# A change to a kernel

A Trainium2 kernel in raw Bass for eight cores. Each change is traced through the code before it is run; then its result is given, and at the end why.

## The inputs

From the reference program:

~~~python
D_MODEL = 1024
BATCH = 1
SEQ = 1024
DEPTH = 1
N_META = 16
BLOCK_Q = 128
HEAD_DIM = 64
N_HEADS_DIFF = 8
DIFF_V_DIM = 2 * HEAD_DIM
D_QK_DIFF = 2 * N_HEADS_DIFF * HEAD_DIM
D_DIFF = N_HEADS_DIFF * DIFF_V_DIM
N_HEADS_SB = 16
D_SB = N_HEADS_SB * HEAD_DIM
D_FF = 4 * D_MODEL
ROPE_THETA = 10000.0
EPS = 1e-6
IN_SIZES = [D_QK_DIFF, D_QK_DIFF, D_DIFF, D_SB, D_SB, D_SB, D_MODEL, D_MODEL]
D_IN = sum(IN_SIZES)
kernel_name = "hybrid_diffattn_stickbreaking_gated"
_drawn_inputs = setup_inputs
def setup_inputs(seed: int = 0) -> dict:
    key = jax.random.key(seed)
    ks = jax.random.split(key, 16)
    nrm = jax.random.normal
    f32 = jnp.float32
    return {
        "x": nrm(ks[0], (BATCH, SEQ, D_MODEL), f32),
        "meta_tokens": nrm(ks[1], (N_META, D_MODEL), f32),
        "norm_mix_g": 1.0 + 0.02 * nrm(ks[2], (DEPTH, D_MODEL), f32),
        "w_in": nrm(ks[3], (DEPTH, D_MODEL, D_IN), f32) * D_MODEL ** -0.5,
        "lambda_q1": 0.1 * nrm(ks[4], (DEPTH, HEAD_DIM), f32),
        "lambda_k1": 0.1 * nrm(ks[5], (DEPTH, HEAD_DIM), f32),
        "lambda_q2": 0.1 * nrm(ks[6], (DEPTH, HEAD_DIM), f32),
        "lambda_k2": 0.1 * nrm(ks[7], (DEPTH, HEAD_DIM), f32),
        "subln_g": 1.0 + 0.02 * nrm(ks[8], (DEPTH, DIFF_V_DIM), f32),
        "w_out_a": nrm(ks[9], (DEPTH, D_DIFF, D_MODEL), f32) * D_DIFF ** -0.5,
        "w_out_b": nrm(ks[10], (DEPTH, D_SB, D_MODEL), f32) * D_SB ** -0.5,
        "w_out": nrm(ks[11], (DEPTH, D_MODEL, D_MODEL), f32) * D_MODEL ** -0.5,
        "norm_mlp_g": 1.0 + 0.02 * nrm(ks[12], (DEPTH, D_MODEL), f32),
        "w_up": nrm(ks[13], (DEPTH, D_MODEL, D_FF), f32) * D_MODEL ** -0.5,
        "w_down": nrm(ks[14], (DEPTH, D_FF, D_MODEL), f32) * D_FF ** -0.5,
        "norm_final_g": 1.0 + 0.02 * nrm(ks[15], (D_MODEL,), f32),
    }
def setup_inputs(seed=0):
    import zlib
    import numpy as np
    out = dict(_drawn_inputs(seed))
    spreads = {}
    factors = {'norm_mix_g': 3.14,
     'lambda_k1': 4.285,
     'lambda_q2': 4.548,
     'subln_g': 18.262,
     'norm_mlp_g': 10.147,
     'norm_final_g': 22.929}
    for name, (base, spread) in spreads.items():
        noise = np.random.default_rng([zlib.crc32(name.encode()), seed]).standard_normal(out[name].shape)
        drawn = base * np.exp(spread * noise) if base else spread * noise
        out[name] = __import__('jax').numpy.asarray(drawn.astype(out[name].dtype))
    for name, factor in factors.items():
        out[name] = (out[name] * factor).astype(out[name].dtype)
    return out
~~~

## The kernel

This version passes the check below. Parts that the changes do not touch are left out, as marked.

~~~python
from contextlib import ExitStack
import itertools
import math
import numpy as np
import concourse.bass as bass
from concourse import mybir
F32 = mybir.dt.float32
F32R = mybir.dt.float32r
ALU = mybir.AluOpType
ACT = mybir.ActivationFunctionType
AXX = mybir.AxisListType.X
CORES = 8
P = 128
BANK = 512
D = 1024
KT = D // P
META = 16
SEQ = 1024
L = META + SEQ
ROWS = SEQ // CORES
HD = 64
# ... lines 22 to 29 left out
KEY_TILES = SEQ // P + 1
TILE_GROUP = 3
GROUPS = KEY_TILES // TILE_GROUP
# ... lines 33 to 37 left out
FIRST_GATE = UNITS * UNIT_SLOTS
N_SLOTS = FIRST_GATE + GATE_PRODUCTS * GATE_SLOTS
RAW, RING = 3, 4
GATE_RAW = RAW + 2
# ... lines 42 to 46 left out
P_Q, P_KA, P_KB, P_V, PRODUCTS = 0, 1, 4, 7, 16
WIDE = 4 * BANK
RAW2, RING2 = 8, 4
HEADS = ("A0", "A1", "B0", "B1")
SCORE_BUF = {"A0": 0, "A1": 1, "B0": 2, "B1": 1}
REST_BUF = {"B0": 3, "B1": 4}
TURN_BUF = {"A": 0, "B0": 2, "B1": 1}
# ... lines 54 to 58 left out
LAST_VALUES = 13
# ... lines 60 to 108 left out
        for kind, what, g in items:
            yield UNITS, (n, 1), kind, UNITS - 1, what, g
ITEMS = list(pe_items())
TURN_NO = {(w, x, g): n for n, (_, _, k, w, x, g) in enumerate([i for i in ITEMS if i[2] == "turn"])}
PROB_NO = {k: n for n, k in enumerate([k for k in TURN_NO if k[1] != "q"])}
VALUE_NO = {(w, x, g): n for n, (_, _, k, w, x, g) in enumerate([i for i in ITEMS if i[2] == "values"])}
# ... lines 115 to 119 left out
def words(ap):
    return ap.bitcast(F32)
class Scratch:
# ... lines 123 to 131 left out
    def sb(self, name, shape, dt=F32):
        return self.ctx.enter_context(self.nc.sbuf_tensor(name, shape, dt))
    def sem(self, name):
        self.used.append(self.nc.alloc_semaphore(name))
        return self.used[-1]
    def sems(self, name, n):
        return [self.sem(f"{name}{i}") for i in range(n)]
def stage_attend(nc, ps, a, hn_hi, hn_lo, outs, o_ssum, o_gain, cos, sin, ident, wide_raw, wide_loaded):
    with Scratch(nc) as s:
        hq_hi, hq_lo = s.sb("hq_hi", [P, KT, ROWS], F32R), s.sb("hq_lo", [P, KT, ROWS], F32R)
        w_raw = s.sb("w_raw", [P, RAW, SLOT])
        w_hi, w_lo = s.sb("w_hi", [P, RING, SLOT], F32R), s.sb("w_lo", [P, RING, SLOT], F32R)
# ... lines 144 to 152 stand in the diff
        o_part = s.sb("o_part", [P, 2, P])
        q_raw, q_sin = (o_part[:, i, :].rearrange("p (h c) -> p h c", h=2) for i in range(2))
        ones = s.sb("ones", [P, 1])
        mx, neg_max, z_sum = s.sb("mx", [P, 2]), s.sb("neg_max", [P, 2]), s.sb("z_sum", [P, 2])
        z_inv, z_coef = s.sb("z_inv", [P, 2]), s.sb("z_coef", [P, 1])
        n_ssum, n_rstd = s.sb("n_ssum", [P, KEY_TILES + 1]), s.sb("n_rstd", [P, KEY_TILES + 1])
        minus_half = s.sb("minus_half", [P, 1])
        lam_in = s.sb("lam_in", [P, 4, HD])
        lam_s, neg_lam = s.sb("lam_s", [P, 8]), s.sb("neg_lam", [P, 1])
        x_loaded, g_loaded, squared = s.sems("x_loaded", KEY_TILES + 1), s.sem("g_loaded"), s.sem("squared")
        mean_eps, rooted = s.sem("mean_eps"), s.sem("rooted")
        scaled, n_turned = s.sem("scaled"), s.sem("n_turned")
        n_hi_done, n_lo_done = s.sem("n_hi_done"), s.sem("n_lo_done")
        ident_zeroed, ident_made, zeroed = s.sem("ident_zeroed"), s.sem("ident_made"), s.sem("zeroed")
        tables, q_tables, lam_loaded = s.sem("tables"), s.sem("q_tables"), s.sem("lam_loaded")
        lam_step, lam_exp = s.sem("lam_step"), s.sem("lam_exp")
        w_loaded = s.sems("w_loaded", GATE_RAW)
        w_hi_done, w_lo_done, w_used = s.sem("w_hi_done"), s.sem("w_lo_done"), s.sem("w_used")
        q_done, ka_done, kb_done, v_done = s.sem("q_done"), s.sem("ka_done"), s.sem("kb_done"), s.sem("v_done")
        q_copied, ka_copied = s.sem("q_copied"), s.sem("ka_copied")
        q_step, q_roped = s.sem("q_step"), s.sem("q_roped")
        swapped = s.sems("swapped", 2)
        sin_done, cos_done, ka_added = s.sem("sin_done"), s.sem("cos_done"), s.sem("ka_added")
        ka_hi_done, ka_lo_done = s.sem("ka_hi_done"), s.sem("ka_lo_done")
        kb_hi_done, kb_lo_done = s.sem("kb_hi_done"), s.sem("kb_lo_done")
        v_hi_done, v_lo_done = s.sem("v_hi_done"), s.sem("v_lo_done")
        scored, masked, maxed, shifted = s.sem("scored"), s.sem("masked"), s.sem("maxed"), s.sem("shifted")
        exped, z_inverted, z_coefed, mixed = s.sem("exped"), s.sem("z_inverted"), s.sem("z_coefed"), s.sem("mixed")
# ... lines 181 to 186 stand in the diff
        norm_tiles = ["meta"] + list(range(SEQ // P)) + ["q"]
        x_bufs = [mask[:, 0:D], att[:, 0, 0:D], att[:, 1, 0:D], att[:, 2, 0:D], att[:, 3, 0:D], outs[:, 0, :], outs[:, 1, :],
                  cos[:, 0:D], sin[:, 0:D], att[:, 4, 0:D]]
        gain = rope[:, :, :].rearrange("p a c -> p (a c)")[:, 0:D]
        junk = s.sb("junk", [P, D])
        def norm_place(t):
            return (0, ROWS) if t == "q" else (0, META) if t == "meta" else (META + t * P, P)
        def normed(n, low, half):
# ... lines 195 to 197 left out
        def product_no(u, p):
            return PRODUCT_NO[u, p]
        def slot_no(u, i):
            return UNIT_SLOTS * u + (i if u else FIRST_SLOTS[i])
        def raw(n):
            at, before = (n % RAW, 0) if n < FIRST_GATE else ((n - FIRST_GATE) % GATE_RAW, FIRST_GATE)
            count = (n - before) // (GATE_RAW if before else RAW) + 1 + (before // RAW if at < RAW else 0)
            place = w_raw[:, at, :] if at < RAW else (rope[:, :, :].rearrange("p a c -> p (a c)"), mask)[at - RAW][:, 0:SLOT]
            return place, w_loaded[at], 16 * count
        def slot_used(n):
            if n >= FIRST_GATE:
                g, i = divmod(n - FIRST_GATE, GATE_SLOTS)
                return (gate_done, g + 1) if i == GATE_SLOTS - 1 else (w_used, 2 * UNITS + (GATE_SLOTS - 1) * g + i + 1)
            u, i = divmod(n, UNIT_SLOTS)
            if u == 0:
# ... lines 213 to 220 stand in the diff
            return w_lo[:, slot % RING, k * n:(k + 1) * n]
        with nc.Block() as block:
            @block.sync
            def _(sp):
# ... lines 225 to 277 left out
            def _(pe):
                def turn_tokens(n):
                    m = norm_place(norm_tiles[n])[1]
                    pe.wait_ge(scaled, n + 1)
                    for half in range(2):
                        if n >= 2:
                            pe.wait_ge(n_lo_done, 2 * (n - 2) + half + 1)
                        for x in range(4):
                            kt = half * 4 + x
                            mm = pe.transpose(ps[:, N_BANKS[n % 2][half], x * P:x * P + m],
                                              x_bufs[n][0:m, kt * P:(kt + 1) * P], ident[0:m, 0:m])
                        mm.then_inc(n_turned, 1)
                def wait_bank(u, p):
                    no = product_no(u, p) - 3
# ... lines 292 to 304 left out
                def queries(u, half):
# ... lines 306 to 308 left out
                    for k in range(4 * half, 4 * half + 4):
# ... lines 310 to 312 left out
                        mm = pe.matmul(out, x_hi, hi(slot, k % 4, 2 * P), start=False, stop=(k == KT - 1))
                    mm.then_inc(q_done if half else w_used, 1)
                def gate_slot(n):
# ... lines 316 to 320 left out
                    for j in range(2):
# ... lines 322 to 325 left out
                        mm = pe.matmul(out, x_hi, hi(slot, j, BANK), start=False, stop=(k == KT - 1))
                    mm.then_inc(gate_done if i == GATE_SLOTS - 1 else w_used, 1)
                def keys(u, b, c, half):
# ... lines 329 to 333 left out
                    for k in range(4 * half, 4 * half + 4):
# ... lines 335 to 337 left out
                        mm = pe.matmul(out, hi(slot, k, P), x_hi, start=False, stop=(k == KT - 1))
                    if half:
                        mm.then_inc((ka_done, kb_done)[b], 1)
                def values(u, t, half):
# ... lines 342 to 346 left out
                    for k in range(4 * half, 4 * half + 4):
# ... lines 348 to 350 left out
                        mm = pe.matmul(out, x_hi, hi(slot, k % 4, 2 * P), start=False, stop=(k == KT - 1))
# ... lines 352 to 370 left out
                def scores(u, head):
                    b, h = HEADS.index(head) // 2, HEADS.index(head) % 2
                    no = len(HEADS) * u + HEADS.index(head)
# ... lines 374 to 386 left out
                def turn(u, what, g):
                    no = TURN_NO[u, what, g]
                    if no:
                        pe.wait_ge(t_lo_done, no)
                    if what == "q":
                        pe.wait_ge(q_roped, u + 1)
                        for n in range(len(HEADS)):
                            mm = pe.transpose(ps[:, T_BANK, n * P:(n + 1) * P], q_twice[:, n, :, :].rearrange("p x c -> p (x c)"), ident[:, :])
                        mm.then_inc(turned, 1)
# ... lines 396 to 398 left out
                    elif g == 0:
                        pe.wait_ge(taken, 2 * u + (1 if what == "B0" else 2))
                    for x in range(TILE_GROUP):
                        k0 = key_col(g * TILE_GROUP + x)
                        mm = pe.transpose(ps[:, T_BANK, x * P:(x + 1) * P], att[:, TURN_BUF[what], k0:k0 + P], ident[:, :])
                    mm.then_inc(turned, 1)
                def weigh(u, what, g):
                    ring = PROB_NO[u, what, g] % 2
                    pe.wait_ge(t_lo_done, TURN_NO[u, what, g] + 1)
                    if what == "A":
                        pe.wait_ge(v_lo_done, KEY_TILES * u + TILE_GROUP * (g + 1))
# ... lines 410 to 425 stand in the diff
                turn_tokens(1)
                for t in range(KEY_TILES):
                    pe.wait_ge(n_lo_done, 2 * (t + 1))
                    part(0, P_V + t, 0)
                    part(0, P_V + t, 1)
# ... lines 431 to 435 left out
                for u in range(UNITS + 1):
                    for p, half in itertools.product(range(PRODUCTS if u else P_V), range(2)):
# ... lines 438 to 441 left out
                        while item is not None and item[:2] == (u, (p, half)):
                            _, _, kind, unit, what, g = item
# ... lines 444 to 451 left out
            def _(act):
# ... lines 453 to 486 left out
                def copy_keys(u, c):
# ... lines 488 to 493 left out
                    act.activation(rope[:, j % 2, 0:n], ps[:, product_no(u, P_KA + c) % 3, 0:n], ACT.Copy).then_inc(ka_copied, 1)
                def keys_a_high(u, c):
# ... lines 496 to 500 left out
                    act.activation(k_stack[0][1][HD:P, k0:k0 + n], rope[HD:P, j % 2, 0:n], ACT.Copy).then_inc(ka_hi_done, 1)
                def keys_b_high(u, c):
# ... lines 503 to 506 left out
                    bank = ps[:, product_no(u, P_KB + c) % 3, 0:n]
                    act.activation(k_stack[1][0][0:HD, k0:k0 + n], bank[0:HD, :], ACT.Copy)
                    act.activation(k_stack[1][1][HD:P, k0:k0 + n], bank[HD:P, :], ACT.Copy).then_inc(kb_hi_done, 1)
                def values_high(u, t):
                    m = META if t == 0 else P
                    act.wait_ge(v_done, KEY_TILES * u + t + 1)
                    if u:
# ... lines 514 to 520 stand in the diff
                    if what == "q":
                        if u:
                            act.wait_ge(scored, 3 * len(HEADS) * u)
                        act.activation(qt_hi[:, :], ps[:, T_BANK, :], ACT.Copy).then_inc(t_hi_done, 1)
                        return
# ... lines 526 to 532 stand in the diff
                                   accum_out=z_sum[:, h:h + 1]).then_inc(exped, 1)
                def sigmoids(u, head):
                    z, rest = SCORE_BUF[head], REST_BUF[head]
                    act.wait_ge(masked, 3 * (len(HEADS) * u + HEADS.index(head) + 1))
                    if head == "B1" and u:
                        act.wait_ge(taken, 2 * u)
# ... lines 539 to 551 stand in the diff
                    values_high(u, 5)
                    sigmoids(u, "B0")
                    values_high(u, 6)
                    turned_high(u, "A", 0)
                    values_high(u, 7)
                    turned_high(u, "A", 1)
                    sigmoids(u, "B1")
                    values_high(u, 8)
                def out_square(u):
                    act.wait_ge(o_summed, u + 1)
                    act.activation(o_part[:, 0, :], outs[:, 0, u * P:(u + 1) * P], ACT.Square, accum_out=o_ssum[:, u:u + 1]).then_inc(o_squared, 1)
# ... lines 563 to 607 left out
                turned_high(0, "A", 1)
                keys_a_high(1, 2)
                turned_high(0, "A", 2)
                keys_b_high(1, 1)
                turned_high(0, "B0", 0)
                keys_b_high(1, 2)
                turned_high(0, "B0", 1)
                split(slot_no(2, S_Q))
# ... lines 616 to 627 stand in the diff
                values_phase(1)
                for u in range(2, UNITS):
                    w, first = u - 1, UNIT_SLOTS * u
                    turned_high(w, "A", 2)
# ... lines 632 to 644 left out
                    split(first + UNIT_SLOTS)
                    keys_a_high(u, 1)
                    turned_high(w, "B1", 0)
# ... lines 648 to 653 stand in the diff
                    split(first + UNIT_SLOTS + 1)
# ... lines 655 to 660 stand in the diff
                    out_square(w)
                    values_phase(u)
                w, first = UNITS - 1, FIRST_GATE
                turned_high(w, "A", 2)
                split(first + 2)
                split(first + 3)
                for n in range(N_SLOTS - FIRST_GATE):
                    for kind, what, group in GATE_ITEMS.get(n, []):
# ... lines 669 to 676 stand in the diff
            @block.vector
            def _(dve):
                def scale(n):
                    m = norm_place(norm_tiles[n])[1]
                    dve.wait_ge(rooted, n + 1)
                    dve.scalar_tensor_tensor(out=x_bufs[n][0:m, :], in0=x_bufs[n][0:m, :], scalar=n_rstd[0:m, n:n + 1],
                                             in1=gain[0:m, :], op0=ALU.mult, op1=ALU.mult).then_inc(scaled, 1)
                def tokens_low(n):
                    m = norm_place(norm_tiles[n])[1]
                    for half in range(2):
                        dve.wait_ge(n_hi_done, 2 * n + half + 1)
                        dve.tensor_tensor(normed(n, 1, half),
                                          ps[:, N_BANKS[n % 2][half], :].rearrange("p (k c) -> p k c", c=P)[:, :, 0:m],
                                          normed(n, 0, half), ALU.subtract).then_inc(n_lo_done, 1)
                def split(n):
# ... lines 692 to 694 left out
                    dve.tensor_tensor(w_lo[:, n % RING, :], raw(n)[0], w_hi[:, n % RING, :], ALU.subtract).then_inc(w_lo_done, 1)
# ... lines 696 to 699 left out
                def add_sin(u, c):
# ... lines 701 to 703 left out
                    dve.tensor_tensor(rope[:, j % 2, 0:n], rope[:, j % 2, 0:n], rope[:, 2 + j % 2, 0:n], ALU.add).then_inc(ka_added, 1)
                def stack_low(b, src, k0, n):
                    for h in range(2):
                        own, other = slice(h * HD, (h + 1) * HD), slice((1 - h) * HD, (2 - h) * HD)
                        stack = k_stack[b][h]
                        last = dve.tensor_tensor(stack[other, k0:k0 + n], src[own, :], stack[own, k0:k0 + n], ALU.subtract)
# ... lines 710 to 714 left out
                def keys_b_low(u, c):
                    j, (k0, n) = 3 * u + c, K_CHUNKS[c]
                    dve.wait_ge(kb_hi_done, j + 1)
                    stack_low(1, ps[:, product_no(u, P_KB + c) % 3, 0:n], k0, n).then_inc(kb_lo_done, 1)
# ... lines 719 to 725 stand in the diff
                    if what == "q":
# ... lines 727 to 733 stand in the diff
                    if u and head == "A1":
                        dve.wait_ge(turned, TURN_NO[u - 1, "B1", GROUPS - 1] + 1)
                    if u and head == "A0":
                        dve.wait_ge(taken, 2 * u)
                    if u and head == "B0":
                        dve.wait_ge(turned, TURN_NO[u - 1, "B0", GROUPS - 1] + 1)
                    if head == "B1":
                        dve.wait_ge(mixed, u + 1)
                    for c, (k0, n) in enumerate(K_CHUNKS):
                        dve.wait_ge(scored, 3 * no + c + 1)
                        dve.scalar_tensor_tensor(out=att[:, buf, k0:k0 + n], in0=ps[:, S_BANKS[c], 0:n], scalar=SCALE,
                                                 in1=mask[:, strict + k0:strict + k0 + n], op0=ALU.mult, op1=ALU.add).then_inc(masked, 1)
                def row_max(u, h):
                    dve.wait_ge(masked, 3 * (len(HEADS) * u + h + 1))
                    dve.reduce_max(mx[:, h:h + 1], att[:, h, :], AXX).then_inc(maxed, 1)
                    dve.wait_ge(maxed, 2 * u + h + 1)
                    dve.tensor_scalar(neg_max[:, h:h + 1], mx[:, h:h + 1], -1.0, None, ALU.mult).then_inc(shifted, 1)
                def mix(u):
                    dve.wait_ge(exped, 2 * u + 2)
                    dve.reciprocal(z_inv[:, :], z_sum[:, :]).then_inc(z_inverted, 1)
                    dve.wait_ge(z_inverted, u + 1)
                    dve.tensor_scalar(z_coef[:, :], z_inv[:, 1:2], z_sum[:, 0:1], neg_lam[:, 0:1], ALU.mult, ALU.mult).then_inc(z_coefed, 1)
                    dve.wait_ge(z_coefed, u + 1)
                    dve.scalar_tensor_tensor(out=att[:, 0, :], in0=att[:, 1, :], scalar=z_coef[:, 0:1], in1=att[:, 0, :],
                                             op0=ALU.mult, op1=ALU.add).then_inc(mixed, 1)
                def scan(u, head):
                    no = 2 * u + (0 if head == "B0" else 1)
                    dve.wait_ge(split_b, 2 * no + 2)
                    r = att[:, REST_BUF[head], :][:, ::-1]
# ... lines 763 to 772 stand in the diff
                    values_low(u, 2)
                    values_low(u, 3)
# ... lines 775 to 781 left out
                    turned_low(u, "A", 0)
                    values_low(u, 7)
# ... lines 784 to 790 stand in the diff
                    scale(n)
                    if n:
# ... lines 793 to 798 left out
                for t in (KEY_TILES - 2, KEY_TILES - 1):
# ... lines 800 to 803 left out
                for n in range(2):
                    dve.tensor_tensor(lam_in[:, 2 * n, :], lam_in[:, 2 * n, :], lam_in[:, 2 * n + 1, :], ALU.mult).then_inc(lam_step, 1)
                    dve.wait_ge(lam_step, 2 * n + 1)
                    dve.reduce_sum(lam_s[:, n:n + 1], lam_in[:, 2 * n, :], AXX).then_inc(lam_step, 1)
                dve.wait_ge(lam_exp, 1)
                dve.tensor_scalar(lam_s[:, 4:5], lam_s[:, 2:3], LAM_INIT, None, ALU.add).then_inc(lam_step, 1)
# ... lines 810 to 854 left out
                turned_low(0, "A", 2)
# ... lines 856 to 859 left out
                keys_b_low(1, 2)
                turned_low(0, "B0", 1)
# ... lines 862 to 875 stand in the diff
                    turned_low(w, "A", 2)
                    split(first + S_KA)
# ... lines 878 to 892 left out
                    keys_a_low(u, 1)
                    turned_low(w, "B1", 0)
# ... lines 895 to 901 stand in the diff
                    split(first + UNIT_SLOTS + 1)
                    add_mask(u, "A0")
# ... lines 904 to 924 stand in the diff
                    m = norm_place(norm_tiles[n])[1]
                    pool.wait_ge(squared, n + 1)
                    pool.tensor_scalar(n_ssum[0:m, n:n + 1], n_ssum[0:m, n:n + 1], 1.0 / D, EPS, ALU.mult, ALU.add).then_inc(mean_eps, 1)
                    pool.wait_ge(mean_eps, n + 1)
                    pool.tensor_tensor(n_rstd[0:m, n:n + 1], n_ssum[0:m, n:n + 1], minus_half[0:m, :], ALU.pow).then_inc(rooted, 1)
                def rotate_queries(u):
# ... lines 931 to 933 left out
                    pool.tensor_tensor(q_twice[:, 0:2, 0, :], q_raw, cos_q[:, :].unsqueeze(1).broadcast_to([P, 2, HD]), ALU.mult).then_inc(q_step, 1)
                    for x in range(2):
                        pool.tensor_tensor(t2[:, :, x, :], q2[:, :, 1 - x, :], s2[:, x, :].unsqueeze(1).broadcast_to([P, 2, HD // 2]),
                                           ALU.mult).then_inc(q_step, 1)
                    pool.wait_ge(q_step, 3 * u + 3)
                    pool.tensor_tensor(q_twice[:, 0:2, 1, :], q_twice[:, 0:2, 0, :], q_sin, ALU.add)
                    pool.tensor_tensor(q_twice[:, 0:2, 0, :], q_twice[:, 0:2, 0, :], q_sin, ALU.add).then_inc(q_roped, 1)
# ... lines 941 to 975 left out
def stage_finish(nc, ps, a, outs, o_ssum, o_gain, gates, ident, wide_raw, w_loaded, out, stored):
    FC = D_FF // BANK
    def halves(x, g):
# ... lines 979 to 985 stand in the diff
    for f in range(1, FC):
        steps += halves("up", f) if f > 1 else []
        steps += [("half", "dn", f - 1, 0)] + turn_of("r", f) + [("half", "dn", f - 1, 1)]
    steps += halves("dn", FC - 1)
    turn_no = {t[1:3]: n for n, t in enumerate([t for t in steps if t[0] == "turn"])}
    using = [t[1:] for t in steps if t[0] == "half"]
    slot_of = {t: n for n, t in enumerate(using)}
    product_no = {t[:2]: n for n, t in enumerate([t for t in using if t[0] != "dn" and t[2] == 0])}
    N = len(using)
    ROWS_OF = {"ub": "ob", "ua": "oa", "wo": "m", "up": "hm"}
    T_BANKS, D_BANKS = (4, 5), (6, 7)
    with Scratch(nc) as s:
        w_hi, w_lo = s.sb("f_hi", [P, RING2, WIDE], F32R), s.sb("f_lo", [P, RING2, WIDE], F32R)
        x_rows, gain, last_gain = s.sb("f_x", [P, D]), s.sb("f_gain", [P, D]), s.sb("f_last_gain", [P, D])
        o_mean, o_root, o_rstd = s.sb("f_o_mean", [P, UNITS]), s.sb("f_o_root", [P, UNITS]), s.sb("f_o_rstd", [P, UNITS])
        merged = s.sb("f_merged", [P, D])
        y = merged
        ssum, rstd = s.sb("f_ssum", [P, 2]), s.sb("f_rstd", [P, 2])
        relu, r = s.sb("f_relu", [P, 2, BANK]), s.sb("f_r", [P, 2, BANK])
        gated = r[:, 0, :]
        wide = {x: [s.sb(f"f_{x}t{i}", [P, n * P], F32R) for i in range(2)] for x, n in (("oa", KT), ("ob", KT), ("r", KT))}
        wide["m"], wide["hm"] = wide["ob"], wide["oa"]
        w_hi_done, w_lo_done, w_used = s.sem("f_w_hi_done"), s.sem("f_w_lo_done"), s.sem("f_w_used")
# ... lines 1009 to 1020 stand in the diff
                return []
            first = at
            while steps[first][0] == "turn":
                first -= 1
            return [slot_of[steps[first][1:]] + RING2]
        for x, g, i in using:
            last = x != "dn" and i == 1
            count += not last
            slot_used.append((done, product_no[x, g] + 1) if last else (w_used, count))
# ... lines 1030 to 1035 left out
        def turned_rows(x, g, i):
            c = g % 2 * BANK
            return wide[x][i][:, c:c + BANK]
        with nc.Block() as block:
            @block.sync
            def _(sp):
# ... lines 1042 to 1055 left out
            def _(pe):
                def turn(x, g):
                    no = turn_no[x, g]
# ... lines 1059 to 1066 left out
                    elif x == "r":
                        pe.wait_ge(emptied, product_no["up", g] + 1)
                    src = r[:, g % 2, :] if x == "r" else source[x][:, g * BANK:(g + 1) * BANK]
                    for i in range(4):
                        mm = pe.transpose(ps[:, T_BANKS[no % 2], i * P:(i + 1) * P], src[:, i * P:(i + 1) * P], ident[:, :])
                    mm.then_inc(turned, 1)
                def half(x, g, i):
                    slot = slot_of[x, g, i]
                    ring = slot % RING2
                    if x == "dn":
                        bank, rows, tiles = ps[:, D_BANKS[i], :], "r", g
                        first, last = g == 0, g == FC - 1
                    else:
                        bank, rows, tiles = ps[:, product_no[x, g] % 4, :], ROWS_OF[x], i
# ... lines 1081 to 1087 stand in the diff
                    pe.wait_ge(*split_done(slot))
                    x_hi, x_lo = turned_rows(rows, tiles, 0), turned_rows(rows, tiles, 1)
                    for k in range(4):
                        kc, wc = slice(k * P, (k + 1) * P), slice(k * BANK, (k + 1) * BANK)
                        pe.matmul(bank, x_hi[:, kc], w_lo[:, ring, wc], start=(first and k == 0), stop=False)
                        pe.matmul(bank, x_lo[:, kc], w_hi[:, ring, wc], start=False, stop=False)
                        mm = pe.matmul(bank, x_hi[:, kc], w_hi[:, ring, wc], start=False, stop=(last and k == 3))
                    mm.then_inc(slot_used[slot][0], 1)
# ... lines 1096 to 1101 left out
            def _(act):
# ... lines 1103 to 1109 left out
                def high(x, g):
                    no, dst = turn_no[x, g], turned_rows(x, g, 0)
                    act.wait_ge(turned, no + 1)
                    if x == "m":
                        act.wait_ge(done, product_no["ub", 1] + 1)
                    if x == "hm":
                        act.wait_ge(done, product_no["ua", 1] + 1)
                    if x == "r" and g >= 2:
                        act.wait_ge(*slot_used[slot_of["dn", g - 2, 1]])
                    if x == "oa":
                        act.activation(dst, ps[:, T_BANKS[no % 2], :], ACT.Copy, scale=o_gain[:, 0:1]).then_inc(hi_done, 1)
                    else:
                        act.activation(dst, ps[:, T_BANKS[no % 2], :], ACT.Copy).then_inc(hi_done, 1)
                def row_norm(n):
                    act.wait_ge(added, 2 * n + 2)
                    junk = ps[:, 6 - 6 * n:8 - 6 * n, :].rearrange("p b c -> p (b c)")
                    if n:
                        act.wait_ge(emptied, len(product_no))
                    act.activation(junk, x_rows[:, :], ACT.Square, accum_out=ssum[:, n:n + 1]).then_inc(squared, 1)
                    act.wait_ge(meaned, n + 1)
                    act.activation(rstd[:, n:n + 1], ssum[:, n:n + 1], ACT.Sqrt).then_inc(rooted, 1)
                def rectify(f):
                    no = product_no["up", f]
                    act.wait_ge(done, no + 1)
# ... lines 1134 to 1149 stand in the diff
                        high(x, g)
                    elif x == "up" and i == 1:
                        rectify(g)
                    for n in splits_behind(at):
# ... lines 1154 to 1156 left out
            def _(dve):
                def split(n):
# ... lines 1159 to 1161 left out
                    dve.tensor_tensor(low_part(n), wide_raw(n), high_part(n), ALU.subtract).then_inc(w_lo_done, 1)
                def low(x, g):
                    no, dst, hi = turn_no[x, g], turned_rows(x, g, 1), turned_rows(x, g, 0)
                    dve.wait_ge(hi_done, no + 1)
                    if x == "oa":
                        dve.scalar_tensor_tensor(out=dst, in0=ps[:, T_BANKS[no % 2], :], scalar=o_gain[:, 0:1], in1=hi,
                                                 op0=ALU.mult, op1=ALU.subtract).then_inc(lo_done, 1)
                    else:
                        dve.tensor_tensor(dst, ps[:, T_BANKS[no % 2], :], hi, ALU.subtract).then_inc(lo_done, 1)
                def empty(x, g):
                    no = product_no[x, g]
# ... lines 1173 to 1182 left out
                    elif x == "wo":
                        if g == 0:
                            dve.wait_ge(x_loaded, 16)
                        dve.tensor_tensor(x_rows[:, c], bank, x_rows[:, c], ALU.add).then_inc(emptied, 1)
                        dve.wait_ge(emptied, no + 1)
                        dve.sem_inc(added, 1)
                    else:
# ... lines 1190 to 1192 left out
                        dve.scalar_tensor_tensor(out=r[:, g % 2, :], in0=bank, scalar=0.0, in1=relu[:, g % 2, :],
                                                 op0=ALU.max, op1=ALU.mult).then_inc(emptied, 1)
                def row_rstd(n):
                    dve.wait_ge(squared, n + 1)
                    dve.tensor_scalar(ssum[:, n:n + 1], ssum[:, n:n + 1], 1.0 / D, EPS, ALU.mult, ALU.add).then_inc(meaned, 1)
                    dve.wait_ge(rooted, n + 1)
                    dve.reciprocal(rstd[:, n:n + 1], rstd[:, n:n + 1]).then_inc(inverted, 1)
                    dve.wait_ge(inverted, n + 1)
                def row_scale(n, row_gain, c):
# ... lines 1202 to 1209 stand in the diff
                dve.wait_ge(o_inverted, 1)
                oa = outs[:, 0, :].rearrange("p (h c) -> p h c", c=P)
                dve.tensor_tensor(oa, oa, o_rstd[:, :].unsqueeze(2).broadcast_to([P, UNITS, P]), ALU.mult).then_inc(o_normed, 1)
# ... lines 1213 to 1220 stand in the diff
                            row_rstd(0)
                            row_scale(0, gain, slice(0, D))
                        low(x, g)
                    elif x != "dn" and i == 1:
                        empty(x, g)
                    for n in splits_behind(at):
                        split(n)
                for half in range(2):
# ... lines 1229 to 1231 left out
                    dve.tensor_tensor(x_rows[:, c], ps[:, D_BANKS[half], :], x_rows[:, c], ALU.add).then_inc(added, 1)
# ... lines 1233 to 1235 left out
def build(nc, a, out):
    with ExitStack() as keep:
        ps = keep.enter_context(nc.psum_tensor("banks", [P, 8, BANK], F32))
        ident = keep.enter_context(nc.sbuf_tensor("ident", [P, P], F32))
# ... lines 1240 to 1242 left out
        outs = keep.enter_context(nc.sbuf_tensor("outs", [P, 2, D], F32))
# ... lines 1244 to 1262 left out
        both = w[:, :, [qa, qb], u].reshape(2, 4, P, 2 * P)
        slots += [both[i].transpose(1, 0, 2).reshape(P, SLOT) for i in range(2)]
        slots += [w[:, :, k, u].transpose(1, 0, 2).reshape(P, SLOT) for k in (ka, kb)]
        both = w[:, :, [va, vb], u].reshape(2, 4, P, 2 * P)
# ... lines 1267 to 1313 left out
~~~

## The check

Each version is built for the chip and then run in the instruction-level simulator with its race detector on. The run must end, and the outputs must be finite and agree with the reference within bounds. A version can fail by a data race, a semaphore race, a deadlock, NaN or inf, wrong values, a read of memory that it has not written, or a refusal by the build. The simulator fills memory that was never written with NaN and refuses most reads of bytes that still belong to an earlier tile.

## Change 1, to the kernel above

~~~diff
--- before.py
+++ after.py
@@ -144,9 +144,9 @@
         k_stack = [[s.sb(f"k_stack{b}{h}", [P, L], F32R) for h in range(2)] for b in range(2)]
         rope = s.sb("rope", [P, 4, K_CHUNKS[0][1]])
         mask = s.sb("mask", [P, L + 1])
-        v = s.sb("v", [P, KEY_TILES, 2, 2, P], F32R)
+        v = s.sb("v", [P, KEY_TILES, 4, 2, HD], F32R)
         att = s.sb("att", [P, 5, L])
-        at_hi, at_lo = s.sb("at_hi", [P, 2, TILE_GROUP * P], F32R), s.sb("at_lo", [P, 2, TILE_GROUP * P], F32R)
+        at = s.sb("at", [P, 2, 2, TILE_GROUP * P], F32R)
         q_twice = s.sb("q_twice", [P, 4, 2, HD])
         cos_q, sin_q = s.sb("cos_q", [P, HD]), s.sb("sin_q", [P, HD])
         qt_hi, qt_lo = s.sb("qt_hi", [P, 4 * P], F32R), s.sb("qt_lo", [P, 4 * P], F32R)
@@ -181,6 +181,7 @@
         split_b, scanned, taken = s.sem("split_b"), s.sem("scanned"), s.sem("taken")
         turned, t_hi_done, t_lo_done = s.sem("turned"), s.sem("t_hi_done"), s.sem("t_lo_done")
         valued, o_parted, o_summed, o_squared = s.sem("valued"), s.sem("o_parted"), s.sem("o_summed"), s.sem("o_squared")
+        b_folded, b_shifted, b_summed = s.sem("b_folded"), s.sem("b_shifted"), s.sem("b_summed")
         gate_done, gate_copied = s.sem("gate_done"), s.sem("gate_copied")
         S_BANKS, T_BANK, O_BANK = (4, 5, 6), 3, 7
         N_BANKS = ((6, 7), (4, 5))
@@ -213,8 +214,10 @@
                 i = FIRST_ORDER[i]
             return {S_Q: (w_used, 2 * u + 1 if u else 2), S_Q + 1: (q_done, u + 1), S_KA: (ka_done, 3 * u + 3), S_KB: (kb_done, 3 * u + 3),
                     S_V: (w_used, 2 * u + 2 if u else 1), S_V + 1: (v_done, KEY_TILES * (u + 1))}[i]
-        def b_sums(x):
-            return ps[:, O_BANK, 2 * P:4 * P].rearrange("p (h x c) -> p h x c", h=2, x=2)[:, :, x, :]
+        def head_a(x):
+            return ps[:, O_BANK, 0:2 * P].rearrange("p (h x c) -> p h x c", h=2, x=2)[:, :, x, :]
+        def fold_place(h):
+            return junk[:, (2 * h) * P:(2 * h + 1) * P], junk[0:HD, (2 * h + 1) * P:(2 * h + 2) * P]
         def hi(slot, k, n):
             return w_hi[:, slot % RING, k * n:(k + 1) * n]
         def lo(slot, k, n):
@@ -410,16 +413,18 @@
                     if what == "A" and g == 0:
                         if u:
                             pe.wait_ge(o_summed, u)
+                    if what != "A" and g == 0 and (u or what == "B1"):
+                        pe.wait_ge(b_folded, 2 * u + int(what[1]))
                     for x in range(TILE_GROUP):
-                        t = g * TILE_GROUP + x
+                        t, q = g * TILE_GROUP + x, slice(x * P, (x + 1) * P)
                         if what == "A":
-                            out, val = ps[:, O_BANK, 0:2 * P], v[:, t, 0, :, :].rearrange("p x c -> p (x c)")
+                            out, val = ps[:, O_BANK, 0:2 * P], v[:, t, 0:2, :, :].rearrange("p h x c -> p (h x c)")
+                            pe.matmul(out, at[:, ring, 1, q], val, start=(t == 0), stop=False)
+                            mm = pe.matmul(out, at[:, ring, 0, q], val, start=False, stop=(t == KEY_TILES - 1))
                         else:
-                            h = int(what[1])
-                            out = ps[:, O_BANK, (2 + h) * P:(3 + h) * P].rearrange("p (x c) -> p x c", c=HD)
-                            val = v[:, t, 1, :, h * HD:(h + 1) * HD]
-                        pe.matmul(out, at_lo[:, ring, x * P:(x + 1) * P], val, start=(t == 0), stop=False)
-                        mm = pe.matmul(out, at_hi[:, ring, x * P:(x + 1) * P], val, start=False, stop=(t == KEY_TILES - 1))
+                            out = ps[:, O_BANK, 2 * P:4 * P].rearrange("p (x c) -> p x c", x=2)
+                            val = v[:, t, 2 + int(what[1]), :, :].rearrange("p x c -> p (x c)")
+                            mm = pe.matmul(out, val, at[:, ring, :, q], start=(t == 0), stop=(t == KEY_TILES - 1))
                     mm.then_inc(valued, 1)
                 pe.wait_ge(ident_made, 1)
                 turn_tokens(0)
@@ -514,7 +519,7 @@
                         act.wait_ge(valued, 3 * GROUPS * u - GROUPS + 1 + t // TILE_GROUP)
                     else:
                         act.wait_ge(zeroed, 3)
-                    act.activation(v[0:m, t, :, 0, :], ps[0:m, product_no(u, P_V + t) % 3, 0:2 * P].rearrange("p (b c) -> p b c", c=P),
+                    act.activation(v[0:m, t, :, 0, :], ps[0:m, product_no(u, P_V + t) % 3, 0:2 * P].rearrange("p (b c) -> p b c", c=HD),
                                    ACT.Copy).then_inc(v_hi_done, 1)
                 def turned_high(u, what, g):
                     act.wait_ge(turned, TURN_NO[u, what, g] + 1)
@@ -526,7 +531,7 @@
                     no = PROB_NO[u, what, g]
                     if no >= 2:
                         act.wait_ge(valued, no - 1)
-                    act.activation(at_hi[:, no % 2, :], ps[:, T_BANK, 0:TILE_GROUP * P], ACT.Copy).then_inc(t_hi_done, 1)
+                    act.activation(at[:, no % 2, 0, :], ps[:, T_BANK, 0:TILE_GROUP * P], ACT.Copy).then_inc(t_hi_done, 1)
                 def exp(u, h):
                     act.wait_ge(shifted, 2 * u + h + 1)
                     act.activation(att[:, h, :], att[:, h, :], ACT.Exp, bias=neg_max[:, h:h + 1],
@@ -539,13 +544,18 @@
                     act.activation(att[:, rest, :], att[:, z, :], ACT.Sigmoid, scale=-1.0).then_inc(split_b, 1)
                     act.wait_ge(split_b, 4 * u + (1 if head == "B0" else 3))
                     act.activation(att[:, z, :], att[:, z, :], ACT.Sigmoid).then_inc(split_b, 1)
+                def shift_b(u, h):
+                    whole, low = fold_place(h)
+                    act.wait_ge(b_folded, 2 * u + h + 1)
+                    if u:
+                        act.wait_ge(b_summed, 2 * (u - 1) + h + 1)
+                    act.activation(low, whole[HD:P, :], ACT.Copy).then_inc(b_shifted, 1)
                 def out_part(u):
-                    act.wait_ge(valued, 3 * GROUPS * (u + 1))
+                    act.wait_ge(b_folded, 2 * u + 2)
                     act.wait_ge(q_roped, min(u + 2, UNITS))
                     if u:
                         act.wait_ge(o_summed, u)
-                    act.activation(o_part[:, 0, :], ps[:, O_BANK, P:2 * P], ACT.Copy, scale=z_inv[:, 0:1])
-                    act.activation(o_part[:, 1, :].rearrange("p (h c) -> p h c", c=HD), b_sums(1), ACT.Copy).then_inc(o_parted, 1)
+                    act.activation(o_part[:, 0, :].rearrange("p (h c) -> p h c", c=HD), head_a(1), ACT.Copy, scale=z_inv[:, 0:1]).then_inc(o_parted, 1)
                 def values_phase(u):
                     exp(u, 1)
                     values_high(u, 4)
@@ -616,12 +626,14 @@
                 turned_high(0, "B0", 2)
                 turned_high(0, "B1", 0)
                 turned_high(0, "B1", 1)
+                shift_b(0, 0)
                 values_high(1, 0)
                 values_high(1, 1)
                 turned_high(0, "B1", 2)
                 split(slot_no(2, S_Q + 1))
                 values_high(1, 2)
                 out_part(0)
+                shift_b(0, 1)
                 exp(1, 0)
                 values_high(1, 3)
                 out_square(0)
@@ -648,6 +660,7 @@
                     keys_b_high(u, 0)
                     keys_a_high(u, 2)
                     keys_b_high(u, 1)
+                    shift_b(w, 0)
                     turned_high(w, "B1", 1)
                     keys_b_high(u, 2)
                     turned_high(w, "B1", 2)
@@ -655,6 +668,7 @@
                     values_high(u, 0)
                     values_high(u, 1)
                     out_part(w)
+                    shift_b(w, 1)
                     exp(u, 0)
                     values_high(u, 2)
                     values_high(u, 3)
@@ -669,8 +683,12 @@
                         if kind == "turn":
                             turned_high(w, what, group)
                     split(first + n + RING)
+                    if n == 8:
+                        shift_b(w, 0)
                     if n == LAST_VALUES:
                         out_part(w)
+                    if n == LAST_VALUES + 1:
+                        shift_b(w, 1)
                     if n % GATE_SLOTS == GATE_SLOTS - 1:
                         open_gates(n // GATE_SLOTS)
                 out_square(w)
@@ -719,7 +737,7 @@
                 def values_low(u, t):
                     m = META if t == 0 else P
                     dve.wait_ge(v_hi_done, KEY_TILES * u + t + 1)
-                    dve.tensor_tensor(v[0:m, t, :, 1, :], ps[0:m, product_no(u, P_V + t) % 3, 0:2 * P].rearrange("p (b c) -> p b c", c=P),
+                    dve.tensor_tensor(v[0:m, t, :, 1, :], ps[0:m, product_no(u, P_V + t) % 3, 0:2 * P].rearrange("p (b c) -> p b c", c=HD),
                                       v[0:m, t, :, 0, :], ALU.subtract).then_inc(v_lo_done, 1)
                 def turned_low(u, what, g):
                     dve.wait_ge(t_hi_done, TURN_NO[u, what, g] + 1)
@@ -727,7 +745,7 @@
                         dve.tensor_tensor(qt_lo[:, :], ps[:, T_BANK, :], qt_hi[:, :], ALU.subtract).then_inc(t_lo_done, 1)
                         return
                     ring = PROB_NO[u, what, g] % 2
-                    dve.tensor_tensor(at_lo[:, ring, :], ps[:, T_BANK, 0:TILE_GROUP * P], at_hi[:, ring, :], ALU.subtract).then_inc(t_lo_done, 1)
+                    dve.tensor_tensor(at[:, ring, 1, :], ps[:, T_BANK, 0:TILE_GROUP * P], at[:, ring, 0, :], ALU.subtract).then_inc(t_lo_done, 1)
                 def add_mask(u, head):
                     no, strict = len(HEADS) * u + HEADS.index(head), int(head[0] == "B")
                     buf = SCORE_BUF[head]
@@ -763,10 +781,19 @@
                     dve.tensor_tensor_scan(r, r, ones[:, 0:1].broadcast_to([P, L]), 1.0, ALU.mult, ALU.mult).then_inc(scanned, 1)
                 def out_sum(u):
                     dve.wait_ge(o_parted, u + 1)
-                    dve.scalar_tensor_tensor(out=outs[:, 0, u * P:(u + 1) * P], in0=ps[:, O_BANK, 0:P], scalar=z_inv[:, 0:1], in1=o_part[:, 0, :],
-                                             op0=ALU.mult, op1=ALU.add)
-                    dve.tensor_tensor(outs[:, 1, u * P:(u + 1) * P].rearrange("p (h c) -> p h c", c=HD), b_sums(0),
-                                      o_part[:, 1, :].rearrange("p (h c) -> p h c", c=HD), ALU.add).then_inc(o_summed, 1)
+                    dve.scalar_tensor_tensor(out=outs[:, 0, u * P:(u + 1) * P].rearrange("p (h c) -> p h c", c=HD), in0=head_a(0), scalar=z_inv[:, 0:1],
+                                             in1=o_part[:, 0, :].rearrange("p (h c) -> p h c", c=HD), op0=ALU.mult, op1=ALU.add).then_inc(o_summed, 1)
+                def fold_b(u, h):
+                    whole, _ = fold_place(h)
+                    dve.wait_ge(valued, VALUE_NO[u, f"B{h}", GROUPS - 1] + 1)
+                    if u:
+                        dve.wait_ge(b_shifted, 2 * (u - 1) + h + 1)
+                        dve.wait_ge(b_summed, 2 * (u - 1) + h + 1)
+                    dve.tensor_reduce(whole, ps[:, O_BANK, 2 * P:4 * P].rearrange("p (x c) -> p c x", x=2), AXX, ALU.add).then_inc(b_folded, 1)
+                def sum_b(u, h):
+                    whole, low = fold_place(h)
+                    dve.wait_ge(b_shifted, 2 * u + h + 1)
+                    dve.tensor_tensor(outs[h * HD:(h + 1) * HD, 1, u * P:(u + 1) * P], whole[0:HD, :], low, ALU.add).then_inc(b_summed, 1)
                 def values_phase(u):
                     add_mask(u, "A1")
                     row_max(u, 1)
@@ -784,7 +811,7 @@
                     turned_low(u, "A", 1)
                     values_low(u, 8)
                 dve.memset(ones[:, :], 1.0).then_inc(zeroed, 1)
-                dve.memset(words(v[:, 0, :, :, :].rearrange("p b x c -> p (b x c)")), 0.0).then_inc(zeroed, 1)
+                dve.memset(words(v[:, 0, :, :, :].rearrange("p h x c -> p (h x c)")), 0.0).then_inc(zeroed, 1)
                 dve.memset(minus_half[:, :], -0.5).then_inc(zeroed, 1)
                 dve.wait_ge(g_loaded, 16)
                 for n in range(len(norm_tiles)):
@@ -862,14 +889,18 @@
                 split(slot_no(2, S_Q))
                 turned_low(0, "B0", 2)
                 turned_low(0, "B1", 0)
+                fold_b(0, 0)
                 turned_low(0, "B1", 1)
                 values_low(1, 0)
+                sum_b(0, 0)
                 add_mask(1, "A0")
                 turned_low(0, "B1", 2)
                 values_low(1, 1)
                 row_max(1, 0)
                 split(slot_no(2, S_Q + 1))
+                fold_b(0, 1)
                 out_sum(0)
+                sum_b(0, 1)
                 values_phase(1)
                 for u in range(2, UNITS):
                     w, first = u - 1, UNIT_SLOTS * u
@@ -895,7 +926,9 @@
                     add_sin(u, 2)
                     keys_b_low(u, 0)
                     keys_a_low(u, 2)
+                    fold_b(w, 0)
                     keys_b_low(u, 1)
+                    sum_b(w, 0)
                     turned_low(w, "B1", 1)
                     keys_b_low(u, 2)
                     turned_low(w, "B1", 2)
@@ -904,21 +937,30 @@
                     row_max(u, 0)
                     values_low(u, 0)
                     values_low(u, 1)
+                    fold_b(w, 1)
                     out_sum(w)
+                    sum_b(w, 1)
                     values_phase(u)
                 w, first = UNITS - 1, FIRST_GATE
                 turned_low(w, "A", 2)
                 split(first + 2)
                 split(first + 3)
                 for n in range(N_SLOTS - FIRST_GATE):
+                    if n == 7:
+                        fold_b(w, 0)
                     for kind, what, group in GATE_ITEMS.get(n, []):
                         if kind == "turn":
                             turned_low(w, what, group)
                     if n == 0:
                         scan(w, "B1")
                     split(first + n + RING)
+                    if n == 8:
+                        sum_b(w, 0)
                     if n == LAST_VALUES:
+                        fold_b(w, 1)
                         out_sum(w)
+                    if n == LAST_VALUES + 1:
+                        sum_b(w, 1)
             @block.gpsimd
             def _(pool):
                 def rstd(n):
@@ -979,7 +1021,7 @@
         return [("half", x, g, 0), ("half", x, g, 1)]
     def turn_of(x, g):
         return [("turn", x, g, 0)]
-    steps = turn_of("ob", 0) + turn_of("ob", 1) + halves("ub", 0) + turn_of("oa", 0) + turn_of("oa", 1) + halves("ub", 1) + halves("ua", 0)
+    steps = halves("ub", 0) + turn_of("oa", 0) + turn_of("oa", 1) + halves("ub", 1) + halves("ua", 0)
     steps += [("half", "ua", 1, 0)] + turn_of("m", 0) + [("half", "ua", 1, 1), ("half", "wo", 0, 0), ("half", "wo", 1, 0)] + turn_of("m", 1)
     steps += [("half", "wo", 0, 1), ("half", "wo", 1, 1)] + turn_of("hm", 0) + turn_of("hm", 1) + halves("up", 0)
     steps += [("half", "up", 1, 0)] + turn_of("r", 0) + [("half", "up", 1, 1)]
@@ -1009,12 +1051,13 @@
         x_loaded, gains_loaded = s.sem("f_x_loaded"), s.sem("f_gains_loaded")
         o_meaned, o_rooted, o_inverted = s.sem("f_o_meaned"), s.sem("f_o_rooted"), s.sem("f_o_inverted")
         o_normed = s.sem("f_o_normed")
+        ob_hi_done, ob_lo_done = s.sem("f_ob_hi_done"), s.sem("f_ob_lo_done")
         turned, hi_done, lo_done = s.sem("f_turned"), s.sem("f_hi_done"), s.sem("f_lo_done")
         done, emptied = s.sem("f_done"), s.sem("f_emptied")
         merged_done, added, relued = s.sem("f_merged_done"), s.sem("f_added"), s.sem("f_relued")
         squared, meaned, rooted, inverted, normed = (s.sem("f_squared"), s.sem("f_meaned"), s.sem("f_rooted"),
                                                      s.sem("f_inverted"), s.sem("f_normed"))
-        source = {"oa": outs[:, 0, :], "ob": outs[:, 1, :], "m": merged[:, :], "hm": y[:, :]}
+        source = {"oa": outs[:, 0, :], "m": merged[:, :], "hm": y[:, :]}
         slot_used, count = [], 0
         def splits_behind(at):
             if at + 1 < len(steps) and steps[at + 1][0] == "turn":
@@ -1081,7 +1124,9 @@
                         first, last = i == 0, i == 1
                         if first and product_no[x, g] >= 4:
                             pe.wait_ge(emptied, product_no[x, g] - 3)
-                    if g == 0 or x == "dn":
+                    if x == "ub" and g == 0:
+                        pe.wait_ge(ob_lo_done, tiles + 1)
+                    elif g == 0 or x == "dn":
                         pe.wait_ge(lo_done, turn_no[rows, tiles] + 1)
                     if slot == slot_of["dn", 0, 0]:
                         pe.wait_ge(squared, 1)
@@ -1134,16 +1179,16 @@
                     if f >= 2:
                         act.wait_ge(emptied, no - 1)
                     act.activation(relu[:, f % 2, :], ps[:, no % 4, :], ACT.Relu).then_inc(relued, 1)
+                def ob_high(g):
+                    act.activation(turned_rows("ob", g, 0), outs[:, 1, g * BANK:(g + 1) * BANK], ACT.Copy).then_inc(ob_hi_done, 1)
                 for g in range(2):
-                    high("ob", g)
+                    ob_high(g)
                     split(g)
                 act.wait_ge(o_meaned, 1)
                 act.activation(o_root[:, :], o_mean[:, :], ACT.Sqrt).then_inc(o_rooted, 1)
                 for n in range(2, RING2):
                     split(n)
                 for at, (kind, x, g, i) in enumerate(steps):
-                    if x == "ob":
-                        continue
                     if kind == "turn":
                         if x == "hm" and g == 0:
                             row_norm(0)
@@ -1202,8 +1247,12 @@
                     dve.scalar_tensor_tensor(out=y[:, c], in0=x_rows[:, c], scalar=rstd[:, n:n + 1], in1=row_gain[:, c],
                                              op0=ALU.mult, op1=ALU.mult).then_inc(normed, 1)
                 dve.tensor_scalar(o_mean[:, :], o_ssum[:, :], 1.0 / P, EPS, ALU.mult, ALU.add).then_inc(o_meaned, 1)
+                def ob_low(g):
+                    dve.wait_ge(ob_hi_done, g + 1)
+                    dve.tensor_tensor(turned_rows("ob", g, 1), outs[:, 1, g * BANK:(g + 1) * BANK], turned_rows("ob", g, 0),
+                                      ALU.subtract).then_inc(ob_lo_done, 1)
                 for g in range(2):
-                    low("ob", g)
+                    ob_low(g)
                     split(g)
                 dve.wait_ge(o_rooted, 1)
                 dve.reciprocal(o_rstd[:, :], o_root[:, :]).then_inc(o_inverted, 1)
@@ -1213,8 +1262,6 @@
                 for n in range(2, RING2):
                     split(n)
                 for at, (kind, x, g, i) in enumerate(steps):
-                    if x == "ob":
-                        continue
                     if kind == "turn":
                         if x == "hm" and g == 0:
                             dve.wait_ge(gains_loaded, 32)
~~~

### Trace

1. Hunks in order.
- `v` becomes `[P, KEY_TILES, 4, 2, HD]`; `at_hi`/`at_lo` become `at[P, 2, 2, 384]`; byte totals are equal.
- New semaphores `b_folded`, `b_shifted`, `b_summed`.
- `b_sums` is replaced by `head_a` (bank 7, columns 0:256) and `fold_place` (columns 0:512 of `junk`).
- `weigh`: A reads `v[:, t, 0:2]`; the B heads swap operands, share columns 256:512 of bank 7 and wait on `b_folded`.
- `values_high`/`values_low` use c=HD; `turned_high`/`turned_low` use `at`.
- `shift_b` is new on ACT, `fold_b` and `sum_b` on DVE, with calls in three phases; `out_part`/`out_sum` treat A only.
- Finish: the "ob" turns go; `ob_high`/`ob_low` split `outs[:, 1, :]` directly, with two semaphores; the `ub` wait changes; the `continue` lines go.

2. Do the A columns keep their meaning? The product's 256 columns are four blocks of 64: blocks 0, 1 are A's 128 values, block 2+h is B head h. `v[0:m, t, :, 0, :]` is [m,4,64], and so is the PSUM view. The A moving operand flattens (h x c), so the bank holds h0hi, h0lo, h1hi, h1lo. `head_a(x)` picks [P,2,64] with h before c, the order of `outs` viewed with c=HD. Correct.

3. B shapes: the stationary operand `v[:, t, 2+h]` flattens to [128 keys, 128 (x c)]; the moving operand `at[:, ring, :, q]` is [128, 2, 128]; the output is [128, 2, 128], 256 fp32 in one bank. Rows 0:64 carry value hi, rows 64:128 value lo; the halves carry probability hi and lo. Summing both directions yields (v_hi+v_lo)(p_hi+p_lo), transposed. Key tile 0 has 16 rows; `v[:, 0]` is zeroed by memset over all 512 elements, so its other rows contribute zero. Correct.

4. Does a `start` destroy a live group? The Trainium skill's PSUM page says `first_mm` clears the bits of the whole bank on the written quadrants, while data remain. B0's t=0 clears A's bits, harmless if A's last group is already issued; the B1 start is likewise after B0. The item order is in left-out lines, but the turn calls run A 0–2, B0 0–2, B1 0–2, and `valued` arithmetic uses that order. No partial sum is split by that order.

5. Now B0 and B1 share columns. Can B1 overwrite B0 before it is read, or collide? B1 g=0 waits `b_folded >= 2u+1`; fold (u,0) is increment 2u+1. B0 of u=1 waits for 2, both folds of unit 0; B0 of u=7 waits for 14. `fold_b` waits `VALUE_NO[u, "Bh", 2] + 1`, so PE has finished those matmuls and its next write to bank 7 is held. PE's A start for u+1 waits `o_summed, u+1`; the chain is fold(u,1) → `b_folded` 2u+2 → `out_part` → `o_parted` → `out_sum` → `o_summed`. ACT reads bank 7 only after both folds, DVE next reads it only after `o_parted`. No two engines meet in bank 7.

6. Scratch in `junk`: places for h=0 are columns 0:128 and 128:256, for h=1 256:384 and 384:512. `fold_b(1,0)` waits `b_shifted` 1 and `b_summed` 1; `fold_b(1,1)` waits 2 and 2. `shift_b(1,0)` overwrites `low` after `b_summed >= 1`. For u=7, h=1 both values are 14. `sum_b(u,h)` waits `b_shifted >= 2u+h+1`, which implies its own fold completed through ACT. Each semaphore has one incrementing engine in order (0,0), (0,1), (1,0)…, so no count is ambiguous.

7. Earlier use of `junk`: its first users are in left-out lines, apparently the norm squares. DVE's `scale` waits `rooted`, whose chain goes through `squared`, so those writes precede the first fold. ACT's `shift_b` waits for that fold. Any other use is not printed.

8. Operand legality. `tensor_reduce` reads one fp32 PSUM input as [p, c, x] and reduces x, a free axis, into an F32 [P,128]; no low-precision accumulation. Its positional order (axis, then op) follows `reduce_max(out, in, AXX)`, extended; the signature is not printed. `shift_b` reads partitions 64:128 and writes 0:64; operands are separate start addresses with one channel count. `sum_b` has both SBUF inputs starting at partition 0, so the Vector page's hang condition for inputs in different quadrants is not met; its output starts at 0 or 64.

9. Does `sum_b` leave the layout the finish stage needs? Partition h*64+c, column u*128+q is feature u*128+h*64+c for row q. The removed turn put block 4g+i transposed at column g*512+i*128; `ob_high(g)` copies `outs[:, 1, g*512:(g+1)*512]` to the same columns of `wide["ob"]`. Identical contents.

10. Could the order deadlock in unit 1's phase? DVE: `turned_low(0,"B1",0)`, fold(0,0), `turned_low(0,"B1",1)`. Fold needs B0's group 2, whose turn is already lowered. ACT: B1 0, B1 1, shift(0,0), `values_high(1,0)`; that needs `valued` 7, B1's group 0, which needs only fold(0,0). DVE's sum(0,0) follows `values_low(1,0)`, which waits `values_high(1,0)`, after the shift on ACT. Then fold(0,1), ACT `out_part(0)`, DVE `out_sum(0)`, ACT shift(0,1), DVE sum(0,1): a straight alternation.

11. In u≥2, fold(w,0) stands behind `keys_b_low(u,0)` and `keys_a_low(u,2)`. PE would hang if its B1 group 0 came before the product KB0. The item table is left out. The turn of B1 1 stands after `keys_b_low(u,1)` on DVE, and values trailing turns would put B1 0 after KB0. The printed lines show no cycle. ACT's shift(w,0) stands before `turned_high(w,"B1",1)`, and DVE's sum(w,0) before `turned_low(w,"B1",1)`, in agreement.

12. The tail: fold at n=7, shift and sum at n=8, fold(w,1) and `out_sum` at 13, the last pair at 14. `hi(slot, j, BANK)` with j in 0..1 takes two k tiles per slot, so four slots per product; two D-wide gates in 512 columns make four products, 16 trips, and 14 is reached. On ACT, shift follows split(first+12); DVE's sum also follows its split(first+12), which already needs ACT's. At 13, ACT waits for the fold that DVE issues there, and DVE then for `o_parted`. `GATE_ITEMS` itself is not printed, so whether B0's last group is at or before the point fold needs cannot be checked.

13. `o_part`: only row 0 is now written by `out_part`, after `q_roped`; `out_sum` reads row 0. `q_sin` in row 1 loses a writer, which removes a hazard only. `out_square` waits `o_summed, u+1`, which the A operation now increments, and it reads only `outs[:, 0]`.

14. Finish counts. `turn_no` now starts at oa 0 = 0, oa 1 = 1, banks 4 and 5 as when they were 2 and 3. `hi_done`/`lo_done` count only the remaining turns, in order; ob has its own semaphores. PE's `ub` 0 halves wait `ob_lo_done` 1 and 2; `ub` 1 follows on the same queue. `high("m")`, which reuses ob's space, waits done of `ub` 1. `splits_behind(0)` gives slot 4, at 1 empty, at 3 walks back to index 1 and gives slot 5; the walk never passes index 0.

15. Is `outs[:, 1]` complete when ACT's first `ob_high` reads it with no wait? DVE's last `sum_b` is in the preceding `nc.Block`. The first finish instruction on DVE reads `o_ssum`, written by ACT's final `out_square`, also without a printed wait, so the design relies on the block's end ordering engines. Whether that orders completion rests on the block itself, which is not printed.

16. Weighing: no race, count error or layout error was found. The riskiest new access is the reuse of bank 7's columns 256:512 by B1 and fold; it is closed by `pe.wait_ge(b_folded, 2 * u + int(what[1]))`. The residue is deadlock through the unseen item order at fold(w,0), then a refusal over `tensor_reduce`. The forecast is a pass.

Verdict before the run: it passes the check (chance of passing: 80 in 100).

### Result

The version passed the check.

## Why change 1 passed

A near version failed with a data race:

~~~text
PsumBankConflict: PSUM bank conflict (core 0): Activation READ(banks) and the earlier DVE READ(banks) both use PSUM bank 7, partitions 0-31, and nothing orders them: the earlier instruction is DVE instruction #141 and engine Activation is only synchronized with DVE instructions through #136.
Prior Instruction I-6438 : DVE TensorReduce wait:S[valued]>=9 out=[dt.float32@junk_set+256:[[1024, 128], [1, 128]]] in=[dt.float32@banks_set+3840:[[4096, 128], [1, 128], [128, 2]]] op=AluOpType.add axis=AxisListType.X  update:S[b_folded]++1
[cut]
~~~

From that version to this one:

~~~diff
--- before.py
+++ after.py
@@ -552,5 +552,5 @@
                     act.activation(low, whole[HD:P, :], ACT.Copy).then_inc(b_shifted, 1)
                 def out_part(u):
-                    act.wait_ge(valued, VALUE_NO[u, "A", GROUPS - 1] + 1)
+                    act.wait_ge(b_folded, 2 * u + 2)
                     act.wait_ge(q_roped, min(u + 2, UNITS))
                     if u:
~~~

The change splits head B's reading of PSUM bank 7 from head A's. DVE's `fold_b` reads columns 256:512, and ACT's `out_part` reads A's half through `head_a(1)`. The columns are disjoint, but the PSUM page of the Trainium skill says two engines on one bank and quadrant collide, reads against reads included. The message applies the same rule: "both use PSUM bank 7, partitions 0-31, and nothing orders them".

The line that keeps it right is `act.wait_ge(b_folded, 2 * u + 2)` in `out_part`. It counts both folds of the unit, so ACT's read comes after DVE's last `tensor_reduce`. DVE next reads the bank in `out_sum`, after `dve.wait_ge(o_parted, u + 1)`.

The near version waited `valued, VALUE_NO[u, "A", GROUPS - 1] + 1`, which for unit 0 is 3 and does not order ACT behind that unit's folds. Its message shows DVE #141 waiting `valued` >= 9, writing `junk_set+256` and reading `banks_set+3840`. That is `fold_b(0, 1)`: `VALUE_NO[0, "B1", 2] + 1` is 9 and `fold_place(1)` starts at column 256 of `junk`; 7 * 512 + 256 = 3840 is the place in bank 7 that every fold reads. Activation was synchronized with DVE only through #136. The ACT instruction is cut from the message; likely it is `out_part(0)`, whose wait is the only line that differs.

On the PE side, `pe.wait_ge(b_folded, 2 * u + int(what[1]))` keeps the next B head off those columns until the fold has read them (removal not run).

On a chip. No chip run of this version is shown, and a pass in the simulator leaves that open.

The trace in hindsight. The forecast was right. Step 5 decided it: "ACT reads bank 7 only after both folds, DVE next reads it only after `o_parted`" is the ordering that the near version lacked. Step 16 instead ranked the PE write of B1 against the fold as riskiest.

One false phrase. Step 10: B1's group 0 "needs only fold(0,0)". `weigh` also waits `t_lo_done`; that is met, because `turned_low(0, "B1", 0)` stands before `fold_b(0, 0)` on DVE.

Steps 4, 7, 11 and 12 rested on left-out lines: the item order, other uses of `junk`, `GATE_ITEMS`. Step 15 rested on the block's end. The pass settles for the simulator the deadlock doubt at `fold_b(w, 0)`, the `tensor_reduce` refusal and the finish stage's unwaited read.

To carry over. When an evacuation of a PSUM bank is split over two engines that read the same quadrant, check that a wait orders each engine's read of that bank after the other's, even where both only read and their columns are disjoint; a wait on the matmuls alone does not order the two readers.
